# A change to a kernel

A Trainium2 kernel in raw Bass. Each change is traced through the code before it is run; then its result is given, and at the end why.

## The inputs

From the reference program:

~~~python
D_MODEL = 2048
BATCH = 1
SEQ = 1024
DEPTH = 1
CHUNK = 64
D_MIX = D_MODEL
EPS = 1e-6
A_WIDTH = D_MIX // 4
A_GROUPS = 4
A_GDIM = A_WIDTH // A_GROUPS
A_BLOCK = 128
B_HEAD_DIM = 64
B_HEADS = (D_MIX // 2) // B_HEAD_DIM
B_KV_HEADS = 4
B_GQA = B_HEADS // B_KV_HEADS
B_WIDTH = B_HEADS * B_HEAD_DIM
B_KV_WIDTH = B_KV_HEADS * B_HEAD_DIM
WINDOW = 128
WIN_CHUNKS = WINDOW // CHUNK
BAND = WIN_CHUNKS * CHUNK
C_WIDTH = D_MIX - A_WIDTH - B_WIDTH
POOL_SIZES = (2, 4, 8, 16)
C_GROUPS = 4
C_GDIM = C_WIDTH // C_GROUPS
REL_BUCKETS = 32
REL_MAX_DIST = 128
IN_SIZES = (A_WIDTH, A_WIDTH, A_WIDTH,
            B_WIDTH, B_KV_WIDTH, B_KV_WIDTH, B_WIDTH,
            C_WIDTH, C_WIDTH)
D_IN = A_WIDTH * 3 + B_WIDTH * 2 + B_KV_WIDTH * 2 + C_WIDTH * 2
kernel_name = "hybrid_gmlp_swa_pool_streaming_encoder"
_drawn_inputs = setup_inputs
def setup_inputs(seed: int = 0) -> dict:
    key = jax.random.key(seed)
    ks = jax.random.split(key, 13)
    f32 = jnp.float32
    n = lambda k, shape: jax.random.normal(k, shape, dtype=f32)
    return {
        "x": n(ks[0], (BATCH, SEQ, D_MODEL)),
        "norm_g": 1.0 + 0.1 * n(ks[1], (DEPTH, D_MODEL)),
        "w_in": n(ks[2], (DEPTH, D_MODEL, D_IN)) * D_MODEL ** -0.5,
        "a_ln_g": 1.0 + 0.1 * n(ks[3], (DEPTH, A_WIDTH)),
        "a_ln_b": 0.1 * n(ks[4], (DEPTH, A_WIDTH)),
        "a_w_s": n(ks[5], (DEPTH, A_GROUPS, A_BLOCK, A_BLOCK)) * A_BLOCK ** -0.5,
        "a_b_s": 1.0 + 0.1 * n(ks[6], (DEPTH, A_GROUPS, A_BLOCK)),
        "b_sinks": n(ks[7], (DEPTH, B_HEADS)),
        "rel_bias": 0.5 * n(ks[8], (REL_BUCKETS, B_HEADS)),
        "c_w_pool": n(ks[9], (DEPTH, C_GROUPS, C_GDIM, C_GDIM)) * C_GDIM ** -0.5,
        "c_scale": 1.0 + 0.1 * n(ks[10], (DEPTH, C_WIDTH)),
        "w_out": n(ks[11], (DEPTH, D_MIX, D_MODEL)) * D_MIX ** -0.5,
        "final_g": 1.0 + 0.1 * n(ks[12], (D_MODEL,)),
    }
def setup_inputs(seed=0):
    import zlib
    import numpy as np
    out = dict(_drawn_inputs(seed))
    spreads = {}
    factors = {'a_ln_g': 3.791,
     'a_ln_b': 3.707,
     'a_b_s': 2.991,
     'b_sinks': 33.159,
     'rel_bias': 3.246,
     'c_scale': 2.752}
    for name, (base, spread) in spreads.items():
        noise = np.random.default_rng([zlib.crc32(name.encode()), seed]).standard_normal(out[name].shape)
        drawn = base * np.exp(spread * noise) if base else spread * noise
        out[name] = __import__('jax').numpy.asarray(drawn.astype(out[name].dtype))
    for name, factor in factors.items():
        out[name] = (out[name] * factor).astype(out[name].dtype)
    return out
~~~

## The kernel

This version passes the check below. Parts that the changes do not touch are left out, as marked.

~~~python
import math
from contextlib import ExitStack
import numpy as np
import concourse.bass as bass
from concourse import mybir
ALU = mybir.AluOpType
ACT = mybir.ActivationFunctionType
AX = mybir.AxisListType
F32 = mybir.dt.float32
F32R = mybir.dt.float32r
P = 128
SEQ, D = 1024, 2048
# ... lines 13 to 15 left out
KT = D // P
# ... lines 17 to 26 left out
PAIRS = 7
PAIR_F, PAIR_TA, PAIR_TB, PAIR_C, PAIR_A, PAIR_O = range(6)
PRODUCTS = 7
STEPS = 2 * PRODUCTS
CHUNKS = PAIRS * STEPS
TOTAL = CHUNKS
# ... lines 33 to 41 left out
def step(p, g):
    return STEPS * p + g
# ... lines 44 to 60 left out
    for before in range(p):
# ... lines 62 to 64 left out
    return 16 * (n - (1 if BUFS[p][role] == BUFS[0][0] else 0))
ADDS = ({Q_A11: 0, Q_A12: 0, Q_S3: 0, Q_S2: 1, Q_S1: 2, Q_S4: 1, Q_A22: 1},) + tuple(
    {Q_A12: 1 if p >= PAIR_O or not early(p) else 0, Q_A11: 1 if early(p) else 0, Q_S2: 1, Q_S1: 2,
     Q_S4: 1, Q_S3: 2 if early(p) else 1, Q_A22: 1} for p in range(1, PAIRS))
def added(p, q, st):
    n = sum(ST * sum(ADDS[b].values()) for b in range(p))
    for k in ORDERS[p]:
        if k == q:
            return n + ADDS[p][q] * (st + 1)
        n += ST * ADDS[p][k]
def first_copies(p, st):
    return ST * sum(1 for b in range(p) if early(b) and b < PAIR_O) + st + 1
def p1_copies(p, st):
    return ST * sum(1 if early(b) else 2 for b in range(p)) + (1 if early(p) else 2) * (st + 1)
def u_copies(p, st):
    return ST * sum(1 for b in range(p) if early(b)) + st + 1
PIECES = 32
PIECE_AT = tuple(step(PAIR_TA, 8) + m for m in range(16)) + tuple(step(PAIR_TB, 11) + m for m in range(16))
PIECE_OF = {t: m for m, t in enumerate(PIECE_AT)}
def piece(m):
    return m // 16, m // 8 % 2, 4 * (m // 16) + m % 8 // 2, m % 2
POOL_AT = step(PAIR_A, 0)
POOL_UNITS = ((0, 0), (0, 1), (1, 0), (1, 1), (0, 2), (0, 3), (1, 2), (1, 3))
SCALE_A22 = {4: (0, 1, 2, 3), 5: (4, 5, 6, 7)}
SUM_S3 = {3: (0, 1, 2, 3), 4: (4, 5, 6, 7)}
SUM_S2 = {5: (0, 1, 2, 3), 6: (4, 5, 6, 7)}
# ... lines 91 to 107 stand in the diff
    return STEPS + n
M_ORDER = (0, 1, 2, 3, 4, 5, 6, 7, 12, 13, 14, 15, 9, 11, 8, 10)
JOBS = (
    (s2(13), "m", 0, (0,)), (s2(15), "m", 1, (1,)), (s2(17), "m", 2, (0,)), (s2(19), "m", 3, (1,)),
    (s2(23), "s", 0, (0, 1)), (s2(25), "t", 0, (0,)), (s2(27), "s", 1, (0, 1)), (s2(29), "t", 1, (0,)),
    (s2(30), "m", 4, (1,)), (s2(32), "m", 5, (0,)), (s2(34), "m", 6, (1,)), (s2(36), "m", 7, (0,)),
    (s2(39), "s", 2, (0, 1)), (s2(41), "t", 2, (0,)), (s2(44), "s", 3, (0, 1)), (s2(46), "t", 3, (0,)),
    (s2(46), "m", 8, (1,)), (s2(48), "m", 9, (0,)), (s2(48), "m", 10, (1,)), (s2(49), "m", 11, (4,)),
    (s2(50), "s", 4, (0, 5)), (s2(51), "t", 4, (1,)), (s2(53), "m", 12, (2,)), (s2(53), "m", 13, (3,)),
    (s2(54), "s", 5, (0, 5)), (s2(55), "t", 5, (1,)), (s2(55), "m", 14, (4,)), (s2(55), "m", 15, (2,)),
    (s2(56), "s", 6, (3, 5)), (s2(57), "t", 6, (0,)), (s2(57), "s", 7, (1, 4)), (s2(58), "t", 7, (2,)))
STAGES = 6
ITEMS = {"m": 1, "s": 3, "t": 2}
def stage_table():
    stored, table, items, sums = [0] * STAGES, {}, 0, 0
    for t, kind, i, pairs in JOBS:
        before = tuple(stored)
        if kind == "m":
            stored[pairs[0]] += 16
        elif kind == "s":
            stored[pairs[0]] += 16
            stored[pairs[1]] += 4 * 16
        else:
            stored[pairs[0]] += 4 * 16
        table[kind, i] = (before, tuple(stored), items, sums)
        items += ITEMS[kind]
# ... lines 134 to 149 left out
def build(nc, x, x_t, w_b, norm_g, ln_g, ln_b, w_s, b_s, sinks, rel_bias, one_hot, inv_count, w_pool,
# ... lines 151 to 157 left out
    with ExitStack() as ctx:
# ... lines 159 to 162 left out
        def place(name, shape, dt=F32, offset=None):
            size = 4 * int(np.prod(shape[1:]))
            if offset is None:
                offset = at[0]
                at[0] += size
            assert offset % 32 == 0 and offset + size <= base + 4 * arena_floats, name
            return nc.alloc_sbuf_tensor_at(name, shape, dt, offset=offset)
# ... lines 170 to 173 left out
        def sem(name):
            return ctx.enter_context(nc.semaphore(name))
        kb = 2048
        at_op = at[0]
        at[0] += 32 * kb
        at_raw = at[0]
        at[0] += 8 * kb
        w_hi = place("w_hi", [P, 2, GW], F32R)
        w_lo = place("w_lo", [P, 2, GW], F32R)
        at_ring = at[0]
        s_ring = place("s_ring", [P, S_SLOTS, 2, HS], F32R)
        at_x1 = at[0]
        at[0] += 8 * kb
        at_va = at[0]
        at[0] += 4 * kb
        at_ln = at[0]
        ln_g_sb = place("ln_g_sb", [P, 512])
        ln_b_sb = place("ln_b_sb", [P, 512])
        w_s_sb = place("w_s_sb", [P, 4, P])
        b_s_sb = place("b_s_sb", [P, 4, P])
        at_k = at[0]
        k_hi = place("k_hi", [P, CHUNK + SEQ], F32R)
        k_lo = place("k_lo", [P, CHUNK + SEQ], F32R)
        at_v = at[0]
        v = place("v", [P, HALVES * ST, P])
        at_vp = at[0]
        v_prev = place("v_prev", [P, HALVES * ST, P])
        at_bias = at[0]
        bias = place("bias", [P, 8, P])
        at_q = at[0]
        q_hi = place("q_hi", [P, HS], F32R)
        at_probs = at[0]
        probs = place("probs", [P, HIST + HS])
        at_pt = at[0]
        probs_t = place("probs_t", [P, HS])
        rstd_row = [place(f"rstd_row{h}", [P, HS]) for h in range(HALVES)]
        diagonal = [row[:].rearrange("p (t i) -> p t i", t=ST) for row in rstd_row]
        at_stage = at[0]
        stage = place("stage", [P, 4, HS], F32R)
        stage_b = place("stage_b", [P, 4, HS], F32R, offset=at_raw)
        k2_hi = place("k2_hi", [P, HS], F32R, offset=at_probs)
        k2_lo = place("k2_lo", [P, HS], F32R, offset=at_pt)
        v2 = place("v2", [P, ST, P], offset=at_q)
        Wb = [[place(f"w_b{b}{c}", [P, GW], offset=at_op + (16 * c + 4 * b) * kb) for c in range(2)] for b in range(3)]
        def quad(name, offset):
            return place(name, [P, 4, HS], offset=offset)
        at_a = (at_op + 12 * kb, at_op + 28 * kb, at_x1, at_x1 + 4 * kb)
        at_b = (at_raw, at_raw + 4 * kb, at_va, at_ln)
        y11 = [quad("kv11", at_b[0]), quad("ta11", at_a[0]), quad("tb11", at_b[0]), quad("tc11", at_a[3]), quad("tg11", at_b[2]),
               quad("o11", at_a[1]), quad("u11", at_b[0])]
        y12 = [quad("va12", at_b[1]), quad("ta12", at_a[1]), quad("tb12", at_b[1]), quad("tc12", at_a[1]), quad("tg12", at_k),
               quad("o12", at_a[0]), quad("u12", at_b[1])]
        y21 = [quad("kv21", at_b[2]), quad("ta21", at_a[2]), quad("tb21", at_b[2]), quad("tc21", at_a[2]), quad("tg21", at_v),
               quad("o21", at_a[3]), quad("u21", at_b[2])]
        y22 = [quad("va22", at_stage), quad("ta22", at_a[3]), quad("tb22", at_b[3]), quad("tc22", at_a[0]), quad("tg22", at_bias),
               quad("o22", at_a[2]), quad("u22", at_b[3])]
        x_quads = {"a11": [quad(f"xa{h}", at_x1 + 4 * h * kb) for h in range(2)],
                   "a12": [quad(f"xb{h}", at_a[h]) for h in range(2)],
                   "a21": [quad("xc0", at_ln), quad("xc1", at_k + 8 * kb)],
# ... lines 233 to 239 stand in the diff
        stage_c = place("stage_c", [P, 4, HS], F32R, offset=at_b[3])
        stages = (stage[:, 0:2, :], stage[:, 2:4, :], stage_b[:, 0:2, :], stage_b[:, 2:4, :],
                  stage_c[:, 0:2, :], stage_c[:, 2:4, :])
        q_tiles = ((y11[PAIR_TA], y21[PAIR_TA]), (y12[PAIR_TB], y22[PAIR_TB]))
        q_lo = tuple(tuple(place(f"q_lo{b}{h}", [P, 4, HS], F32R, offset=at_q_lo) for h, at_q_lo in enumerate(pair))
                     for b, pair in enumerate(((at_a[0], at_a[2]), (at_b[1], at_b[3]))))
        q_gates = ((y12[PAIR_TA], y22[PAIR_TA]), (y11[PAIR_TB], y21[PAIR_TB]))
        q_from = (((PAIR_TA, Q_A11), (PAIR_TA, Q_A22)), ((PAIR_TB, Q_S4), (PAIR_TB, Q_S1)))
        c_out = (y11[PAIR_C], y21[PAIR_C])
        pool_src = (y12[PAIR_C], y22[PAIR_C])
        a_out = (y12[PAIR_A], y22[PAIR_A])
        pool_x = place("pool_x", [P, HIST + HS], offset=at_raw)
        pool_a = place("pool_a", [P, HIST + HS], offset=at_raw + 4 * 528)
        pool_b = place("pool_b", [P, HIST + HS], offset=at_raw + 8 * 528)
        aux = place("aux", [P, HS], offset=at_q)
        mixed_0 = place("mixed_0", [P, 4, HS], offset=at_a[1])
        mixed_1 = place("mixed_1", [P, 4, HS], offset=at_b[1])
        final_g_sb = place("final_g_sb", [P, D], offset=at_v)
        residual = place("residual", [P, ST, 512], offset=at_stage)
        norm_g_sb = sb("norm_g_sb", [P, KT])
        minus_g_sb = sb("minus_g_sb", [P, KT])
        sink_sb = sb("sink_sb", [P, HEADS])
        rel_sb = sb("rel_sb", [REL_BUCKETS, HEADS])
        one_hot_sb = sb("one_hot_sb", [REL_BUCKETS, REL])
        table_sb = sb("table_sb", [HEADS, REL])
        inv_sb = sb("inv_sb", [P, 4, HIST])
# ... lines 266 to 302 left out
            q, i = FIRST[n // 2], 4 * (n % 2) + k
            return q, i, s_ring[:, i, 0, :], s_ring[:, i, 1, :]
        def sum_tiles(r):
            first, second = ((y11[PAIR_TA], y21[PAIR_TA]), (y12[PAIR_TB], y22[PAIR_TB]), c_out, a_out)[r // 2]
            j = 2 * (r % 2)
            return first[:, j, :], first[:, j + 1, :], second[:, j, :], second[:, j + 1, :]
        def m_tile(n):
            kt = M_ORDER[n]
            return (y11[PAIR_TA], y12[PAIR_TB], a_out[0], c_out[0])[kt // 4][:, kt % 4, :]
        def stage_pairs(kind, i):
            for t, k, n, pairs in JOBS:
                if k == kind and n == i:
                    return tuple(stages[pair] for pair in pairs)
        T = [psum(f"t_bank{i}") for i in range(2)]
        N = [psum(f"n_bank{i}") for i in range(4)]
        e_banks = ctx.enter_context(nc.psum_tensor("e_bank", [P, 2, 512], F32))
        E = [e_banks[:, i, :] for i in range(2)]
        PT_bank, O_bank = T[0], T[1]
        SGU_BANKS = ((E[0], E[1], E[0], E[1]), (T[0], T[1], E[0], E[1]))
        act_warm = sem("act_warm")
        first_loaded = [sem(f"first_loaded{i}") for i in range(8)]
        hi_done, lo_done, group_done = sem("hi_done"), sem("lo_done"), sem("group_done")
        norm_g_loaded = sem("norm_g_loaded")
        a11_loaded = [sem(f"a11_loaded{i}") for i in range(KB)]
        a12_loaded, a21_loaded, a22_loaded = ([sem(f"{a}_loaded{h}") for h in range(2)] for a in ("a12", "a21", "a22"))
        bank_done = [sem(f"bank_done{i}") for i in range(ST)]
        f_hi_done, f_lo_done = sem("f_hi_done"), sem("f_lo_done")
        f_saved = [sem(f"f_saved{i}") for i in range(S_SLOTS)]
        a22_scaled, s3_made, s2_made, s1_made, s4_made = (sem("a22_scaled"), sem("s3_made"), sem("s2_made"),
                                                          sem("s1_made"), sem("s4_made"))
        rows_loaded, rows_squared = [sem(f"rows_loaded{i}") for i in range(2)], sem("rows_squared")
        ln_loaded = sem("ln_loaded")
        consts_loaded, consts_set = sem("consts_loaded"), sem("consts_set")
        table_copied, table_stored, bias_loaded = sem("table_copied"), sem("table_stored"), sem("bias_loaded")
        table_made = sem("table_made")
        root_done, rstd_done, diagonal_made = sem("root_done"), sem("rstd_done"), sem("diagonal_made")
        rows_made, rows_copied = sem("rows_made"), sem("rows_copied")
        k_scaled, k_turned, v_evac, va_evac = sem("k_scaled"), sem("k_turned"), sem("v_evac"), sem("va_evac")
        k_hi_done, k_lo_done = sem("k_hi_done"), sem("k_lo_done")
        k2_saved, v2_saved, k2_loaded, v2_loaded = sem("k2_saved"), sem("v2_saved"), sem("k2_loaded"), sem("v2_loaded")
        v_ready = sem("v_ready")
        ln_var, ln_root, ln_done = sem("ln_var"), sem("ln_root"), sem("ln_done")
        q_hi_done, q_lo_done = sem("q_hi_done"), sem("q_lo_done")
        s_ready, shifted, exp_done, p_ready = sem("s_ready"), sem("shifted"), sem("exp_done"), sem("p_ready")
        sink_set, scaled = sem("sink_set"), sem("scaled")
        pt_ready, pt_evac, o_ready, o_evac = sem("pt_ready"), sem("pt_evac"), sem("o_ready"), sem("o_evac")
        sgu_ready, mixed_done = sem("sgu_ready"), sem("mixed_done")
        mixed_saved, mixed_loaded = sem("mixed_saved"), [sem(f"mixed_loaded{h}") for h in range(HALVES)]
        sums_made, s_hi_done, s_lo_done = sem("sums_made"), sem("s_hi_done"), sem("s_lo_done")
        stored = [sem(f"stored{i}") for i in range(STAGES)]
        s_loaded = [sem(f"s_loaded{i}") for i in range(S_SLOTS)]
        s_free = sem("s_free")
        w_loaded = [[sem(f"w_loaded{b}{c}") for c in range(2)] for b in range(3)]
        w_summed, y11_summed, y21_summed = sem("w_summed"), sem("y11_summed"), sem("y21_summed")
        first_copied, p1_copied, u_copied = sem("first_copied"), sem("p1_copied"), sem("u_copied")
        y_added = sem("y_added")
        y_scaled_t, y_gated = sem("y_scaled_t"), sem("y_gated")
        pool_in, pool_ready, c_done, a_done = sem("pool_in"), sem("pool_ready"), sem("c_done"), sem("a_done")
        first_res_loaded, res_loaded, res_added = sem("first_res_loaded"), sem("res_loaded"), sem("res_added")
        final_g_loaded = sem("final_g_loaded")
        ssq_done, y_weighed, ssq_summed = sem("ssq_done"), sem("y_weighed"), sem("ssq_summed")
# ... lines 364 to 366 left out
        def w_source(J):
            p, j = divmod(J, STEPS)
            return Wb[BUFS[p][ROLE[p][j // 2]]][j % 2]
        def wait_weights(eng, J, part):
# ... lines 371 to 373 left out
            p, j = divmod(J, STEPS)
# ... lines 375 to 379 left out
        def wait_stored(eng, kind, i, after=True, pairs=range(STAGES)):
            for pair in pairs:
                count = STORED[kind, i][1 if after else 0][pair]
                if count > 0:
                    eng.wait_ge(stored[pair], count)
        def job_pairs(kind, i):
            for t, k, n, pairs in JOBS:
                if k == kind and n == i:
                    return pairs
        block = ctx.enter_context(nc.Block())
        @block.sync
        def _(sp):
            def load_first(n, part):
                sp.dma_start(Wb[BUFS[0][0]][n][:, 512 * part:512 * part + 512],
                             w_b[0, FIRST_BLOCKS[0][0], n, :, 512 * part:512 * part + 512]
                             ).then_inc(first_loaded[4 * n + part], 16)
            def load_a11(r):
                sp.dma_start(a11[r][:], x_t[0, r]).then_inc(a11_loaded[r], 16)
            def load_quad(name, h, done):
                half, k0 = {"a12": (0, KB), "a21": (1, 0), "a22": (1, KB)}[name]
                sp.dma_start(x_quads[name][h][:], x_t[half, k0 + 4 * h:k0 + 4 * h + 4].rearrange("k p s -> p k s")
                             ).then_inc(done[h], 16)
            def save_first(n):
                for k in range(4):
                    q, i, hi, lo = first_slot(n, k)
                    sp.wait_ge(f_lo_done, first_index(n, k))
                    sp.dma_start(x_parts[q, i].rearrange("p h s -> p (h s)"),
                                 s_ring[:, i, :, :].bitcast(F32).rearrange("p h s -> p (h s)")).then_inc(f_saved[i], 16)
# ... lines 408 to 416 stand in the diff
                return bass.AP(a.tensor, 0, [[0, P], [1, n]])
            def load_constants():
                for dst, src in ((rel_sb[:], rel_bias), (one_hot_sb[:], one_hot), (sink_sb[:], rows(sinks, HEADS)),
                                 (inv_sb[:].rearrange("p g i -> p (g i)"), rows(inv_count, 4 * HIST)),
                                 (w_pool_sb[:].rearrange("p g i -> p (g i)"), w_pool), (c_scale_sb[:], c_scale)):
                    sp.dma_start(dst, src).then_inc(consts_loaded, 16)
            def load_layer_constants():
                sp.wait_ge(rows_squared, 4)
                for dst, src in ((ln_g_sb[:], rows(ln_g, 512)), (ln_b_sb[:], rows(ln_b, 512)),
                                 (w_s_sb[:].rearrange("p g i -> p (g i)"), w_s),
                                 (b_s_sb[:].rearrange("p g i -> p (g i)"), rows(b_s, 512))):
                    sp.dma_start(dst, src).then_inc(ln_loaded, 16)
            def save_table():
                sp.wait_ge(table_copied, 1)
                sp.dma_start(table.rearrange("q h r -> h q r"),
                             table_sb[:].unsqueeze(1).broadcast_to([HEADS, CHUNK, REL])).then_inc(table_stored, 16)
            def save_keys_values(half):
                sp.wait_ge(k_lo_done, 2 * half + 2)
                for part, src in ((0, k2_hi), (1, k2_lo)):
                    sp.dma_start(k_second[part, :, HS * half:HS * half + HS], src[:].bitcast(F32)
                                 ).then_inc(k2_saved, 16)
                sp.wait_ge(v_evac, 2 * ST * (half + 1))
                sp.dma_start(v_second[:, ST * half:ST * half + ST, :], v2[:]).then_inc(v2_saved, 16)
            def save_mixed(half):
                sp.wait_ge(mixed_done, 4 * half + 4)
                sp.dma_start(mixed_dram[half], va[half][:]).then_inc(mixed_saved, 16)
            def save_split(part, slot, lo, done):
                sp.dma_start(part[:, 0, :], slot.bitcast(F32)).then_inc(done, 16)
# ... lines 445 to 474 left out
            def load_s(n):
                p, j = divmod(n, STEPS)
                q = ORDERS[p][j // 2]
                parts = x_parts if p < PAIR_O else m_parts
                if n == STEPS * PAIR_O:
                    wait_stored(sp, "m", 7)
                if n == STEPS * PAIR_O + 1:
                    wait_stored(sp, "m", 13)
                if n == STEPS * PAIR_O + 3:
                    wait_stored(sp, "m", 15)
                if n == STEPS * PAIR_O + 4:
                    wait_stored(sp, "t", 3)
                if n == STEPS * PAIR_O + 5:
                    wait_stored(sp, "t", 7)
                for k in range(4):
                    b = 4 * n + k
                    if k < 3:
                        sp.wait_ge(s_free, 3 * (n - 2) + k + 1)
                    else:
                        sp.wait_ge(group_done, n - 2 + 1)
                    if n < STEPS + 2:
                        sp.wait_ge(f_saved[b % S_SLOTS], 16 * PRODUCTS)
                    sp.dma_start(s_ring[:, b % S_SLOTS, :, :].bitcast(F32).rearrange("p h s -> p (h s)"),
                                 parts[q, 4 * (j % 2) + k].rearrange("p h s -> p (h s)")
                                 ).then_inc(s_loaded[b % S_SLOTS], 16)
            def load_w(buf, p, block_of, c):
                sp.dma_start(Wb[buf][c][:], w_b[p, block_of, c]).then_inc(w_loaded[buf][c], 16)
            def split_done(n):
                sp.wait_ge(lo_done, split_index(n, split_parts(n) - 1) + 1)
            def sums_done(p, count):
                sp.wait_ge(w_summed, 8 * p + count)
            def pair_loads(n):
                p, j = divmod(n, STEPS)
                first, second, third = BUFS[p]
                following = p + 1 < PAIRS
                for c in range(2):
                    if p == PAIR_F:
                        if j == 1 + c:
                            split_done(2 + c)
                            load_w(second, p, B22, c)
                        if j == 8 + c:
                            sums_done(p, 5 + c)
                            load_w(first, p, B22, c)
                            split_done(n)
                            load_w(third, p, B21, c)
                        if j == 10 + c:
                            sums_done(p, 7 + c)
                            load_w(third, p + 1, FIRST_BLOCKS[p + 1][0], c)
# ... lines 523 to 530 stand in the diff
                            split_done(n)
                            load_w(first, p, B22, c)
                        if j == 6 + c:
                            split_done(n)
                            load_w(third, p, B12, c)
                        if j == 9 + c:
                            sums_done(p, 5 + c)
                            load_w(first, p, B21, c)
                        if following and j == 10 + c:
                            split_done(n)
                            load_w(third, p + 1, FIRST_BLOCKS[p + 1][0], c)
                        if following and j == 11 + c:
                            sums_done(p, 7 + c)
                            load_w(first, p + 1, FIRST_BLOCKS[p + 1][1], c)
                        if following and j == 12 + c:
                            split_done(n)
                            load_w(second, p + 1, FIRST_BLOCKS[p + 1][2], c)
                    else:
                        if j == 8 + c:
                            split_done(n)
                            load_w(third, p, B21, c)
                        if following and j == 6 + c:
                            split_done(n)
                            load_w(second, p + 1, FIRST_BLOCKS[p + 1][0], c)
                        if following and j == 11 + c:
                            sums_done(p, 7 + c)
                            load_w(third, p + 1, FIRST_BLOCKS[p + 1][1], c)
                        if following and j == 12 + c:
                            split_done(n)
# ... lines 560 to 581 left out
            def result_loads(n):
                p, j = divmod(n, STEPS)
                if n == STEPS * PAIR_A + 5:
# ... lines 585 to 589 left out
                if n == STEPS * PAIR_A + 7:
# ... lines 591 to 594 left out
                if n == STEPS * PAIR_A + 13:
                    sp.wait_ge(a_done, 1)
                    sp.dma_start(y11[PAIR_O][:], x_rows(0, 0)).then_inc(first_res_loaded, 16)
                if n == STEPS * PAIR_O + 2:
                    sp.wait_ge(a_done, 2)
                    sp.dma_start(final_g_sb[:], rows(final_g, D)).then_inc(final_g_loaded, 16)
                if n == STEPS * PAIR_O + 8:
                    sp.dma_start(y11[PAIR_O + 1][:], x_rows(0, 2)).then_inc(first_res_loaded, 16)
                if p >= PAIR_O:
                    i = 3 * (p - PAIR_O)
                    for k, (at_step, m, c) in enumerate(((6, 0, 1), (9, 1, 1), (12, 1, 0))):
                        if j == at_step:
                            if i + k > 0:
                                sp.wait_ge(res_added, i + k)
                            sp.dma_start(residual[:], x_rows(m, 2 * (p - PAIR_O) + c)).then_inc(res_loaded, 16)
            load_first(0, 0)
            sp.dma_start(norm_g_sb[:], norm_g).then_inc(norm_g_loaded, 16)
            load_a11(0)
            for r in range(1, KB):
                load_first(r // 4, r % 4)
                load_a11(r)
            second, third = BUFS[0][1:]
            load_w(second, 0, FIRST_BLOCKS[0][1], 0)
            load_quad("a12", 0, a12_loaded)
            save_first(0)
            load_w(second, 0, FIRST_BLOCKS[0][1], 1)
            load_quad("a12", 1, a12_loaded)
            for n in range(CHUNKS):
                J = n
                save_jobs(J)
                if n < STEPS - 1:
                    save_first(n + 1)
# ... lines 627 to 634 stand in the diff
                    load_quad("a21", 1, a21_loaded)
                    load_quad("a22", 0, a22_loaded)
                if n == 2:
                    load_quad("a22", 1, a22_loaded)
                if n == 5:
                    load_constants()
                if n == AT_TABLE + 2:
                    save_table()
                if n == 14:
                    load_layer_constants()
# ... lines 645 to 651 stand in the diff
                        save_keys_values(half)
                    if n == AT_SGU[half][1] + 2:
                        save_mixed(half)
                if J == PIECE_AT[15] + 1:
# ... lines 656 to 663 stand in the diff
                                              (2, y11[PAIR_O + 1], y_normed, 4), (3, y12[PAIR_O + 1], y_normed, 8)):
                        sp.wait_ge(done, count)
                        sp.dma_start(out[0:HS, 512 * c:512 * c + 512].rearrange("(t r) d -> r t d", t=ST), y[:]
                                     ).then_inc(y_stored, 16)
            for st in range(ST):
                s0 = HS + P * st
                for c, y, done, count in ((3, y22[PAIR_O + 1], y_normed, 8 + 2 * st + 1),
                                          (0, y21[PAIR_O], y_scaled, 8 + 2 * st + 1),
                                          (2, y21[PAIR_O + 1], y_normed, 8 + 2 * st + 2),
                                          (1, y22[PAIR_O], y_scaled, 8 + 2 * st + 2)):
                    sp.wait_ge(done, count)
                    sp.dma_start(out[s0:s0 + P, 512 * c:512 * c + 512], y[:, st, :]).then_inc(y_stored, 16)
            sp.wait_ge(y_stored, 16 * (4 + 4 * ST))
        @block.gpsimd
        def _(pool):
            settled = [0]
            def settle(ins):
                settled[0] += 1
                ins.then_inc(pool_settled, 1)
                pool.wait_ge(pool_settled, settled[0])
            pool.memset(ones[:], 1.0).then_inc(consts_set, 1)
            pool.memset(eps_sb[:], EPS).then_inc(consts_set, 1)
            settle(pool.memset(ident[:], 0.0))
            pool.affine_select(out=ident[:], in_=ident[:], compare_op=ALU.not_equal, fill=1.0, base=0,
                               pattern=[[-1, P]], channel_multiplier=1).then_inc(consts_set, 1)
            pool.wait_ge(consts_loaded, 16 * 6)
# ... lines 690 to 697 left out
        def _(sc):
# ... lines 699 to 704 left out
            def square_piece(p, q):
                y, m, c = {Q_A11: (y11, 0, 0), Q_S4: (y12, 0, 1), Q_S3: (y22, 1, 1), Q_A22: (y21, 1, 0)}[q]
                k = {Q_S4: 1, Q_S3: 2, Q_A22: 3}.get(q)
# ... lines 708 to 712 left out
            def finish_first():
                sc.wait_ge(ssq_summed, 1)
                sc.activation(root_y[0][:], ssq_sum[0][:], ACT.Sqrt, bias=eps_sb[:], scale=1.0 / D
# ... lines 716 to 726 left out
            def second_root(st, n, count):
                sc.wait_ge(ssq_summed, count)
                sc.activation(root_y[1][:, st:st + n], ssq_sum[1][:, st:st + n], ACT.Sqrt, bias=eps_sb[:], scale=1.0 / D
# ... lines 730 to 743 left out
                q, i, hi, lo = first_slot(n, k)
                src, scale = first_source(q, i)
                if q == Q_A12:
                    sc.wait_ge(a12_loaded[i // 4], 16)
                elif q == Q_A11:
                    sc.wait_ge(a11_loaded[i], 16)
                elif q == Q_S2:
                    sc.wait_ge(s2_made, i + 1)
                elif q == Q_S1:
                    sc.wait_ge(s1_made, i + 1)
                elif q == Q_S4:
                    sc.wait_ge(s4_made, i + 1)
                elif q == Q_S3:
                    sc.wait_ge(s3_made, i + 1)
                else:
                    sc.wait_ge(a22_scaled, i + 1)
                if n >= 2:
                    if k < 3:
                        sc.wait_ge(s_free, 3 * (n - 2) + k + 1)
                    else:
                        sc.wait_ge(group_done, n - 2 + 1)
                    sc.wait_ge(f_saved[i], 16 * (n // 2))
                if scale is None:
                    sc.activation(hi, src[:], ACT.Copy).then_inc(f_hi_done, 1)
                else:
                    sc.activation(hi, src[:], ACT.Copy, scale=scale).then_inc(f_hi_done, 1)
            def scale_a22(r):
                sc.wait_ge(a22_loaded[r // 4], 16)
                sc.activation(a22[r][:], a22[r][:], ACT.Copy, scale=gain(Q_A22, r)).then_inc(a22_scaled, 1)
            def square_rows(t):
                sc.wait_ge(rows_loaded[t % 2], 16 * (t // 2 + 1))
                sc.activation(row_tile[t][:], row_tile[t][:], ACT.Square, accum_out=ssq_x[:, t:t + 1]
                              ).then_inc(rows_squared, 1)
            def row_roots(half):
                sc.wait_ge(consts_set, 3)
                sc.wait_ge(rows_squared, ST * (half + 1))
                sc.activation(root_row[:, half, :], ssq_x[:, ST * half:ST * half + ST], ACT.Sqrt, bias=eps_sb[:],
                              scale=1.0 / D).then_inc(root_done, 1)
            def copy_rows(half):
                sc.wait_ge(rows_made, half + 1)
                sc.activation(rstd_row[half][:], E[1], ACT.Copy).then_inc(rows_copied, 1)
            def keys_values(half):
                sc.wait_ge(rstd_done, half + 1)
                sc.wait_ge(f_lo_done, 4 * STEPS)
                if half == 1:
                    sc.wait_ge(v2_saved, 16)
                for st in range(ST):
                    if half == 0:
                        sc.wait_ge(y11_summed, st + 1)
                    else:
                        sc.wait_ge(y_added, added(PAIR_F, Q_A22, st))
                    scale, y = rstd_col[:, half, st:st + 1], kv[half][:, st, :]
                    sc.activation(y[:, 0:2 * P], y[:, 0:2 * P], ACT.Copy, scale=scale).then_inc(k_scaled, 1)
                    sc.activation(v[:, ST * half + st, :], y[:, 2 * P:3 * P], ACT.Copy, scale=scale).then_inc(v_evac, 1)
                    sc.activation(v2[:, st, :], y[:, 3 * P:4 * P], ACT.Copy, scale=scale).then_inc(v_evac, 1)
            def keys_hi(half):
                for pair, dst in ((0, k_hi[:, CHUNK + HS * half:CHUNK + HS * half + HS]), (1, k2_hi[:])):
                    sc.wait_ge(k_turned, 2 * half + pair + 1)
                    if pair == 1 and half == 1:
                        sc.wait_ge(k2_saved, 32)
                    sc.activation(dst, T[pair][:], ACT.Copy).then_inc(k_hi_done, 1)
# ... lines 805 to 856 left out
            def copy_first(p, sts):
                if p == PAIR_TA:
                    sc.wait_ge(f_lo_done, 4 * STEPS)
# ... lines 860 to 882 left out
            def copy_u(p, sts):
                if p == PAIR_TA:
                    sc.wait_ge(rows_squared, ROW_TILES)
# ... lines 886 to 894 left out
            def copies_of(J, before):
                pp, jj = divmod(J - 1 if before else J, STEPS)
# ... lines 897 to 941 left out
            for J in range(TOTAL):
                p, j = divmod(J, STEPS)
                if 0 < J < 2 * STEPS:
# ... lines 945 to 951 left out
                for r in SCALE_A22.get(J, ()):
                    scale_a22(r)
                if 0 < J < STEPS - 1:
                    for k in range(4):
                        first_hi(J + 1, k)
                for t in ROWS_SQUARED.get(J, ()):
# ... lines 958 to 961 left out
                for half in range(HALVES):
                    if J == AT_ROOT[half]:
                        row_roots(half)
                    if J == AT_TURN[half] + 1:
                        keys_hi(half)
                    if J == AT_ROWS[half] + 1:
                        copy_rows(half)
                    if J == AT_KV[half]:
                        keys_values(half)
                    if J == AT_GELU[half]:
                        va_out(half)
                    if J == AT_STATS[half]:
# ... lines 974 to 980 left out
                was_p, was_j = divmod(J - 1, STEPS)
                if J >= 2 * STEPS:
# ... lines 983 to 1011 left out
        def _(ve):
# ... lines 1013 to 1124 left out
            def weight_sums(n):
                p, j = divmod(n, STEPS)
# ... lines 1127 to 1161 left out
            def first_of_y22(p):
                if p == PAIR_TA:
                    ve.wait_ge(rows_squared, ROW_TILES)
# ... lines 1165 to 1298 left out
            def softmax_scores(m):
# ... lines 1300 to 1308 left out
                for c in range(2):
                    rows = slice(64 * c, 64 * c + 64)
                    for tl in range(2):
                        at, t = 256 * tl + 64 * c, 2 * tp + tl
                        last = ve.scalar_tensor_tensor(
                            out=logits[rows, 2 * tl:2 * tl + 2, 0:P], in0=e_banks[rows, :, at:at + P],
                            scalar=score_scale[rows, half, t:t + 1], in1=bias[rows, 2 * (i % 4):2 * (i % 4) + 2, :],
# ... lines 1316 to 1370 left out
            for n in range(CHUNKS):
                J = n
                p, j = divmod(n, STEPS)
# ... lines 1374 to 1380 left out
                if 0 < n < STEPS - 1:
                    if n <= 8:
                        weight_sums(n)
                    for r in SUM_S3.get(n, ()):
                        sum_s3(r)
                    for r in SUM_S2.get(n, ()):
                        sum_s2(r)
                    for r in SUM_S1.get(n, ()):
                        sum_s1(r)
                    for r in SUM_S4.get(n, ()):
                        sum_s4(r)
                    split_lo(J + 1)
                    for k in range(4):
                        first_lo(n + 1, k)
                if n == 5:
                    for st in range(ST):
                        sum_y11(st)
                if n == 8:
                    for st in range(ST):
                        sum_y21(st)
                if J - 1 in PIECE_OF:
                    softmax_scores(PIECE_OF[J - 1])
                if STEPS <= J + 1 < TOTAL:
                    split_lo(J + 1)
                if J in PIECE_OF and PIECE_OF[J] % 2 == 0:
                    query_lo(PIECE_OF[J])
                for k, gate in enumerate(GATES):
                    if J == gate[0]:
                        scale_rows(k)
                if J - 3 in PIECE_OF:
                    values_out(PIECE_OF[J - 3])
                if J - 1 in PIECE_OF:
# ... lines 1413 to 1419 stand in the diff
                    settle(ve.memset(w_s_sb[64:128, :, 0:64], 0.0))
                for half in range(HALVES):
                    if J == AT_ROOT[half]:
                        row_norms(half)
                    if J == AT_TURN[half] + 1:
                        keys_lo(half)
                    if J == AT_STATS[half]:
                        layer_stats(half)
                    if J == AT_NORM[half][0]:
                        layer_roots(half)
                        layer_norm(half, 0)
                        layer_norm(half, 1)
                    if J == AT_NORM[half][1]:
                        layer_norm(half, 2)
                        layer_norm(half, 3)
                    for k in range(2):
                        if J == AT_SGU[half][k] + 1:
                            mixed(half, 2 * k)
                            mixed(half, 2 * k + 1)
                if J == AT_ROWS[1] + 1:
                    previous_values()
                u = J - POOL_AT
                if 0 <= u < 8:
                    pool_gate(u)
                if 0 <= u + 1 < 8:
                    pool_half(u + 1)
# ... lines 1446 to 1485 left out
        def _(pe):
# ... lines 1487 to 1525 left out
            def operand_ready(n, k):
                b = 4 * n + k
                if n < STEPS:
# ... lines 1529 to 1548 left out
            def pair_step(n):
                J = n
                p, c = n // STEPS, n % 2
# ... lines 1552 to 1578 left out
            def last_product():
                n0 = CHUNKS - 2
# ... lines 1581 to 1599 left out
            def scores(m):
# ... lines 1601 to 1610 left out
                for tl in range(2):
                    at = P * (2 * tp + tl)
                    q0 = HS * half + at
                    for k, (q_part, k_part) in enumerate(((q_hi, k_hi), (q_hi, k_lo), (tile_lo, k_hi))):
                        for a in range(2):
                            rows = slice(64 * a, 64 * a + 64)
                            mm = pe.matmul(E[a][:, 256 * tl:256 * tl + WINDOW], q_part[rows, at:at + P],
                                           k_part[rows, q0:q0 + WINDOW], start=k == 0, stop=k == 2)
# ... lines 1619 to 1669 left out
            for J in range(TOTAL):
# ... lines 1671 to 1685 left out
                for half in range(HALVES):
                    for k in range(2):
                        if J == AT_SGU[half][k]:
                            sgu(half, 2 * k)
                            sgu(half, 2 * k + 1)
                    if J == AT_ROWS[half]:
                        row_factors(half)
                    if J == AT_TURN[half]:
# ... lines 1694 to 1715 left out
def kernel(x, norm_g, w_in, a_ln_g, a_ln_b, a_w_s, a_b_s, b_sinks, rel_bias, c_w_pool, c_scale, w_out, final_g):
# ... lines 1717 to 1724 left out
    arrays = {
# ... lines 1726 to 1738 left out
        "final_g": final_g.reshape(1, D),
# ... lines 1740 to 1744 left out
    out = nc.dram_tensor("out_dram", (SEQ, D), F32, kind="ExternalOutput").ap()
    build(nc, *args, out)
    r = run_bass_kernel_spmd(nc, [arrays], core_ids=[0])
    return r.results[0]["out_dram"].reshape(1, SEQ, D)
~~~

## The check

Each version is built for the chip and then run in the instruction-level simulator with its race detector on. The run must end, and the outputs must be finite and agree with the reference within bounds. A version can fail by a data race, a semaphore race, a deadlock, NaN or inf, wrong values, a read of memory that it has not written, or a refusal by the build. The simulator fills memory that was never written with NaN and refuses most reads of bytes that still belong to an earlier tile. The race detector takes semaphore waits and drains, with what follows from them, as order. Queue order serves between TensorE's matmuls and transposes, except in the row-tile case below; on another engine it does not order a compute instruction's write after an earlier compute instruction's read, whatever the distance. It also counts as data races, when nothing orders them, two engines on one PSUM bank and 32-partition quadrant, reads included; two matmuls from different row tiles of one tiling mode into one bank and quadrant; and two Pool instructions in which different Q7 cores both read or both write the same 16 partitions, the cores being counted from each operand's start partition. A wait on an engine's compute instruction covers its earlier compute instructions. Most reads of SBUF or PSUM bytes last written under another tensor's name are refused, padding included.

## Change 1, to the kernel above

~~~diff
--- before.py
+++ after.py
@@ -91,17 +91,17 @@
 SUM_S1 = {7: (0, 1, 2, 3), 8: (4, 5, 6, 7)}
 SUM_S4 = {9: (0, 1, 2, 3), 10: (4, 5, 6, 7)}
 ROW_TILES = HALVES * ST
-ROWS_LOADED = {9: (0, 1), 11: (2, 3), 13: (4, 5), 15: (6, 7)}
-ROWS_SQUARED = {10: (0, 1), 12: (2, 3), 14: (4, 5), 16: (6, 7)}
-AT_ROOT = (12, 16)
-AT_ROWS = (13, 19)
-AT_KV = (14, 17)
-AT_TURN = (15, 18)
+ROWS_LOADED = {10: (0, 1), 11: (2, 3), 13: (4, 5), 15: (6, 7)}
+ROWS_SQUARED = {12: (0, 1), 13: (2, 3), 15: (4, 5), 17: (6, 7)}
+AT_ROOT = (13, 17)
+AT_ROWS = (14, 20)
+AT_KV = (14, 18)
+AT_TURN = (15, 19)
 AT_TABLE = 8
-AT_GELU = (13, 17)
-AT_STATS = (14, 18)
-AT_NORM = ((15, 16), (19, 19))
-AT_SGU = ((17, 18), (19, 20))
+AT_GELU = (14, 18)
+AT_STATS = (15, 19)
+AT_NORM = ((16, 17), (19, 20))
+AT_SGU = ((18, 19), (20, 21))
 K_1 = (0, 2, 4, 6, 12, 14, 8, 10)
 K_2 = (1, 3, 5, 7, 13, 15, 9, 11)
 def s2(n):
@@ -233,7 +233,7 @@
                    "a22": [quad(f"xd{h}", at_k + 4 * h * kb) for h in range(2)]}
         a11, a12, a21, a22 = ([x_quads[name][r // 4][:, r % 4, :] for r in range(KB)]
                               for name in ("a11", "a12", "a21", "a22"))
-        row_tile = [place(f"rows{t}", [P, D], offset=((at_ln, at_k + 8 * kb), (at_x1, at_x1 + 4 * kb))[t // 4][t % 2])
+        row_tile = [place(f"rows{t}", [P, D], offset=((at_ln, at_k + 8 * kb), (at_x1, at_x1 + 4 * kb))[min(t // 2, 1)][t % 2])
                     for t in range(ROW_TILES)]
         kv = (y11[PAIR_F], y21[PAIR_F])
         va = (y12[PAIR_F], y22[PAIR_F])
@@ -408,9 +408,9 @@
             def load_rows(t):
                 if t == 0:
                     sp.wait_ge(f_lo_done, 40)
-                if t == 4:
+                if t == 2:
                     sp.wait_ge(s4_made, KB)
-                if t >= 2:
+                if t >= 4:
                     sp.wait_ge(rows_squared, t - 1)
                 sp.dma_start(row_tile[t][:], x[P * t:P * t + P, :]).then_inc(rows_loaded[t % 2], 16)
             def rows(a, n):
@@ -523,8 +523,8 @@
                         if j == 11 + c:
                             split_done(10 + c)
                             load_w(first, p + 1, FIRST_BLOCKS[p + 1][1], c)
-                        if j == 12 + c:
-                            split_done(n)
+                        if j == 13:
+                            split_done(12 + c)
                             load_w(second, p + 1, FIRST_BLOCKS[p + 1][2], c)
                     elif early(p):
                         if j == c:
@@ -627,8 +627,6 @@
                 if n == 0:
                     load_w(third, 0, FIRST_BLOCKS[0][2], 0)
                     load_quad("a21", 0, a21_loaded)
-                if STEPS <= n + 2 < STEPS + 2:
-                    load_s(n + 2)
                 pair_loads(n)
                 if n == 1:
                     load_w(third, 0, FIRST_BLOCKS[0][2], 1)
@@ -645,7 +643,7 @@
                 if n == 16:
                     sp.wait_ge(table_stored, 16)
                     load_bias(0)
-                for t in ROWS_LOADED.get(n, ()):
+                for t in ROWS_LOADED.get(n, ()) if n < STEPS - 1 else ():
                     load_rows(t)
                 for half in range(HALVES):
                     if n == AT_TURN[half] + 2:
@@ -656,8 +654,10 @@
                     second_keys()
                 if J == PIECE_AT[15] + 3:
                     second_values()
-                if STEPS + 2 <= n + 2 < CHUNKS:
+                if STEPS <= n + 2 < CHUNKS:
                     load_s(n + 2)
+                for t in ROWS_LOADED.get(n, ()) if n >= STEPS - 1 else ():
+                    load_rows(t)
                 result_loads(n)
                 if n == CHUNKS - 2:
                     for c, y, done, count in ((0, y11[PAIR_O], y_scaled, 4), (1, y12[PAIR_O], y_scaled, 8),
@@ -1413,7 +1413,7 @@
                     softmax_norm(PIECE_OF[J - 1])
                 if n > 8:
                     weight_sums(n)
-                if J == 15:
+                if J == 16:
                     ve.wait_ge(ln_loaded, 16 * 4)
                     ve.memset(k_hi[:, 0:CHUNK].bitcast(F32), 0.0)
                     ve.memset(k_lo[:, 0:CHUNK].bitcast(F32), 0.0)
~~~

### Trace

1. Hunks in order.
 - Schedule tables: row loads start at 10, squares move to 12, 13, 15 and 17, and root, rows, turn, gelu, stats, norm and sgu mostly move by one step.
 - `row_tile`: the index becomes `min(t // 2, 1)`. Tiles 0 and 1 stay at `at_ln` and `at_k + 8 * kb`; tiles 2 to 7 go to `at_x1` and `at_x1 + 4 * kb`.
 - `load_rows`: the `s4_made` wait moves from t == 4 to t == 2, and the `rows_squared` wait applies only from t >= 4.
 - `pair_loads`: both halves of `second` are loaded at j == 13 instead of 12 and 13.
 - `load_s(14)` and `load_s(15)` move behind `pair_loads`. Row loads from n >= 13 move behind `load_s`.
 - The `memset` of `k_hi`, `k_lo` and `w_s_sb` moves from 15 to 16.

2. Row tile addresses. With kb = 2048 bytes, a tile of 2048 floats is 8192 bytes, which is 4 kb.
 - The slots are t=0: ln, t=1: k+8kb, t=2: x1, t=3: x1+4kb, t=4: x1, t=5: x1+4kb, t=6: x1, t=7: x1+4kb.
 - Tile t >= 4 overwrites tile t-2 and waits `rows_squared, t - 1`. For t=4 that is 3, so tiles 0 to 2 are squared; for t=7 it is 6, so tiles 0 to 5 are squared.
 - The reuse of bytes is closed by that line.

3. Are the bytes at `at_x1` free when tile 2 arrives?
 - They hold `xa0` and `xa1`, the a11 tiles. The old code let tile 4 in there after `s4_made, KB` plus `rows_squared, 3`.
 - `SUM_S4` ends at step 10, after the sums of steps 3 to 8 on the same engine, and a wait on an engine's compute instruction covers its earlier compute instructions.
 - The bodies of the sums and `first_source` are left out, so which sum sits in x1 is not seen. The wait kept at t == 2 fits x1 being last read by the S4 sums. Tile 3 follows tile 2 on the same queue behind that wait.
 - No fault is shown here.

4. Which increments can meet the waits on the row loads? The lines are `sp.dma_start(row_tile[t][:], ...).then_inc(rows_loaded[t % 2], 16)` and `sc.wait_ge(rows_loaded[t % 2], 16 * (t // 2 + 1))`.
 - Tiles 0, 2, 4 and 6 share `rows_loaded[0]`; tiles 1, 3, 5 and 7 share `rows_loaded[1]`.
 - Before the change, t=2 waited `rows_squared, 1`, so tile 0 had landed, been awaited and been squared before tile 2's DMA was issued. At most one load per semaphore was in flight.
 - After the change, t=2 waits only `s4_made, KB` and t=3 waits nothing.

5. Does something else order tile 0's consumption before tile 2's issue? The sync queue is run by hand.
 - n=10: `load_rows(0)` waits `f_lo_done, 40` and issues on `rows_loaded[0]`; `load_rows(1)` issues on `rows_loaded[1]`. `load_s(12)` is not issued, since n + 2 = 12 < STEPS = 14.
 - n=11: `save_first(12)` waits for `f_lo_done` of group 12, which the Vector engine makes at its step 11 from `first_hi(12)` at ACT step 11. `pair_loads(11)` waits `split_done(10)` and `sums_done(0, 8)`. Then `load_rows(2)` waits `s4_made, 8`, made at Vector step 10.
 - The wait on tile 0 is in `square_rows(0)`, now at ACT step 12 and after `first_hi(13)`. Nothing awaited at n=10 or n=11 descends from ACT step 12.
 - Completion of the earlier DMA is not implied by the queue: the Trainium skill's DMA page states that completion is not FIFO per issuing engine.
 - So tiles 0 and 2 can both be in flight on `rows_loaded[0]`, and ACT's wait for 16 can be met by a mix of both DMAs' per-engine increments. The same page gives this case and asks for one semaphore per in-flight slot.
 - Tiles 1 and 3 do the same on `rows_loaded[1]`. This is a semaphore race on every schedule in the ordering sense, whatever the timing.

6. Later tiles: t=4 waits `rows_squared, 3`, so tile 2 is consumed first. t=5 waits 4, so tile 3 is consumed. t=6 waits 5 and t=7 waits 6. The overlap exists only for the pairs (0, 2) and (1, 3).

7. Could the new order deadlock before that?
 - n=13: `load_s(15)` waits on group 13's `s_free` and `group_done`; that group needs `first_hi(13)` at ACT step 12. Then t=4 and t=5 wait for squares at ACT step 13, whose tiles were issued at n=11.
 - n=14: `load_layer_constants` waits `rows_squared, 4`, met at ACT step 13.
 - n=15: t=6 and t=7 wait for 5 and 6, met at ACT step 15 from loads at n=13; ACT's step 16 operand comes from `load_s(16)` at n=14.
 - n=12: `load_s(14)` needs `f_saved` of slots 0 to 3 at 16 * 7; `save_first(12)` is issued in the iteration before.
 - No cycle shows.

8. `pair_loads` at j == 13: c=0 waits `split_done(12)` and c=1 waits `split_done(13)`, the same splits as before, so each half of the buffer is free. `load_s` loses no wait by its move.

9. Root and value chain: `row_roots(0)` at 13 follows the squares of tiles 2 and 3 in the same ACT step and waits `rows_squared, 4`. `keys_values(0)` at 14 waits `rstd_done`, which follows that root, so v2's write over tile 1's bytes is ordered after its square. `keys_values(1)` at 18 waits `v2_saved`, saved at n=17.

10. Half 1 has stats and the first norm both at 19. The Vector engine runs `layer_stats(1)` before `layer_roots(1)`, and ACT's root follows `AT_STATS` at its own step 19. The bodies are left out; nothing printed makes a cycle. The sgu, row and turn spacings keep their relative order: rows at 20, sgu(1, 2) at 21 on E.

11. The memset at 16 still precedes `keys_lo(0)` at `AT_TURN[0] + 1` = 16 and `layer_norm(0, 0)` at 16 on the Vector engine, and the sgu at 18. `copy_u` and `first_of_y22` for TA wait `rows_squared, ROW_TILES`, so the x1 bytes are guarded; the step at which ACT reaches `copy_u` is left out.

12. Weighing: the one fault met on every schedule is the dropped order between loads sharing a row semaphore. A stale read of a row tile could follow from it, but the unordered increments are the primary finding. The forecast is that the detector reports a semaphore race on `rows_loaded`.

Verdict before the run: it fails with a semaphore race (chance of passing: 5 in 100).

### Result

The version failed with a semaphore race.

~~~text
SemaphoreRace: Activation (I-1805) waits for semaphore $146 rows_loaded0 >= 16, which can be met by SP (I-283) (incremented it to 16) and also by SP (I-298) (incremented it to 32): on hardware the wait may pass after either.
~~~

## Trying a fix

Step 5 found this fault: Activation's wait for `rows_loaded0` >= 16 can be met by SP I-283, tile 0, or I-298, tile 2. The repair can separate the four loads now in flight; four semaphores keep tiles 2 and 3 early, whereas restoring `t >= 2` would delay them.

~~~diff
--- before.py
+++ after.py
@@ -331,5 +331,5 @@
         a22_scaled, s3_made, s2_made, s1_made, s4_made = (sem("a22_scaled"), sem("s3_made"), sem("s2_made"),
                                                           sem("s1_made"), sem("s4_made"))
-        rows_loaded, rows_squared = [sem(f"rows_loaded{i}") for i in range(2)], sem("rows_squared")
+        rows_loaded, rows_squared = [sem(f"rows_loaded{i}") for i in range(4)], sem("rows_squared")
         ln_loaded = sem("ln_loaded")
         consts_loaded, consts_set = sem("consts_loaded"), sem("consts_set")
@@ -413,5 +413,5 @@
                 if t >= 4:
                     sp.wait_ge(rows_squared, t - 1)
-                sp.dma_start(row_tile[t][:], x[P * t:P * t + P, :]).then_inc(rows_loaded[t % 2], 16)
+                sp.dma_start(row_tile[t][:], x[P * t:P * t + P, :]).then_inc(rows_loaded[t % 4], 16)
             def rows(a, n):
                 return bass.AP(a.tensor, 0, [[0, P], [1, n]])
@@ -772,5 +772,5 @@
                 sc.activation(a22[r][:], a22[r][:], ACT.Copy, scale=gain(Q_A22, r)).then_inc(a22_scaled, 1)
             def square_rows(t):
-                sc.wait_ge(rows_loaded[t % 2], 16 * (t // 2 + 1))
+                sc.wait_ge(rows_loaded[t % 4], 16 * (t // 4 + 1))
                 sc.activation(row_tile[t][:], row_tile[t][:], ACT.Square, accum_out=ssq_x[:, t:t + 1]
                               ).then_inc(rows_squared, 1)
~~~

Tiles 0 to 3 each get their own semaphore. Tile t >= 4 reuses that of tile t - 4 only after `rows_squared` reaches t - 1, so the earlier tile was awaited and squared. Two more semaphores are needed; the number 146 and the printed list suggest a total below the 256 on the core, of which some are reserved, though left-out lines add some. A fault hidden behind the first, such as the left-out step of `copy_u` or the new order of half 1, remains the smaller risk. Chance of passing: 85 in 100.

The patched version passed the check.

The pass confirms that separate semaphores for tiles 0 to 3 remove the race, and that no fault behind it fails this check; the patched version was not run on a chip. The patch cures the fault. It adds no wait, keeps the early loads of tiles 2 and 3 and the rest of the change, and costs two more semaphores. No run tested any single hunk of the change by itself. The semaphore total and the step of `copy_u` rested on left-out lines.

## Why change 1 failed

The deciding rule is on the Trainium skill's DMA page: DMAs in flight together need separate semaphores where one is awaited before the other, since a later DMA's per-engine increments can fill the count that an earlier one's wait expects. Before the change, `if t >= 2:` over `sp.wait_ge(rows_squared, t - 1)` protected these loads.

A chip would be exposed too: the page reports stale data on trn2 from this pattern. This kernel was not run on one.

The trace in hindsight. Steps 4 and 5 decided it, and they hold. Step 7's "ACT's step 16 operand comes from `load_s(16)`" is a guess: the printed `load_s` fills `s_ring`, and no printed ACT line reads that at step 16. Steps 3, 9 and 10 also lean on left-out bodies (the sums, `row_norms`, the layer roots). The patched version keeps the schedule and row slots that those steps rest on, and its pass settles them for the check only.

To carry over. When a change lets DMA loads run further ahead by dropping a wait on their consumer, check whether two loads that share a completion semaphore can now be in flight before the first one's wait. If they can, give each its own semaphore, restore the order, or make the first wait count the full increments of all the loads in flight.
